# A change to a kernel

A Trainium2 kernel in Tile. Each change is traced through the code before it is run; then its result is given, and at the end why.

## The inputs

From the reference program:

~~~python
D_MODEL = 2048
BATCH = 1
SEQ = 256
DEPTH = 2
HEAD_DIM = 128
ROPE_THETA = 10000.0
BLOCK_Q = 128
EPS = 1e-6
NEG_INF = -1e30
A_HEADS = 8
A_KV_HEADS = 2
IDX_HEADS = 16
IDX_DIM = 128
IDX_TOPK = 256
CONV_CH = 1024
CONV_WIDTH = 31
C_HEADS = 8
N_BRANCH = 3
A_WIDTH = A_HEADS * HEAD_DIM
A_KV_WIDTH = A_KV_HEADS * HEAD_DIM
C_WIDTH = C_HEADS * HEAD_DIM
SPLITS = (A_WIDTH, A_KV_WIDTH, A_KV_WIDTH, A_WIDTH,
          IDX_HEADS * IDX_DIM, IDX_DIM, IDX_HEADS,
          2 * CONV_CH, CONV_CH,
          C_WIDTH, C_WIDTH, C_WIDTH, C_WIDTH,
          N_BRANCH * D_MODEL)
IN_WIDTH = sum(SPLITS)
kernel_name = "hybrid_dsa_conformer_stickbreak_block"
_drawn_inputs = setup_inputs
def setup_inputs(seed: int = 0) -> dict:
    key = jax.random.key(seed)
    ks = jax.random.split(key, 14)
    f32 = jnp.float32
    nrm = lambda k, shape, scale: jax.random.normal(k, shape, f32) * scale
    return {
        "x": nrm(ks[0], (BATCH, SEQ, D_MODEL), 1.0),
        "norm_w": 1.0 + nrm(ks[1], (DEPTH, D_MODEL), 0.02),
        "w_in": nrm(ks[2], (DEPTH, D_MODEL, IN_WIDTH), D_MODEL ** -0.5),
        "conv_w": nrm(ks[3], (DEPTH, CONV_WIDTH, 1, CONV_CH), CONV_WIDTH ** -0.5),
        "conv_b": nrm(ks[4], (DEPTH, CONV_CH), 0.01),
        "conv_ln_w": 1.0 + nrm(ks[5], (DEPTH, CONV_CH), 0.02),
        "conv_ln_b": nrm(ks[6], (DEPTH, CONV_CH), 0.01),
        "w_a_out": nrm(ks[7], (DEPTH, A_WIDTH, D_MODEL), A_WIDTH ** -0.5),
        "w_b_out": nrm(ks[8], (DEPTH, CONV_CH, D_MODEL), CONV_CH ** -0.5),
        "w_c_out": nrm(ks[9], (DEPTH, C_WIDTH, D_MODEL), C_WIDTH ** -0.5),
        "w_out": nrm(ks[10], (DEPTH, D_MODEL, D_MODEL), (2.0 * D_MODEL) ** -0.5),
        "final_norm_w": 1.0 + nrm(ks[11], (D_MODEL,), 0.02),
    }
def setup_inputs(seed=0):
    import zlib
    import numpy as np
    out = dict(_drawn_inputs(seed))
    spreads = {}
    factors = {'norm_w': 4.499, 'conv_b': 8.0, 'conv_ln_w': 8.0, 'conv_ln_b': 8.0, 'final_norm_w': 2.91}
    for name, (base, spread) in spreads.items():
        noise = np.random.default_rng([zlib.crc32(name.encode()), seed]).standard_normal(out[name].shape)
        drawn = base * np.exp(spread * noise) if base else spread * noise
        out[name] = __import__('jax').numpy.asarray(drawn.astype(out[name].dtype))
    for name, factor in factors.items():
        out[name] = (out[name] * factor).astype(out[name].dtype)
    return out
~~~

## The kernel

This version passes the check below. Parts that the changes do not touch are left out, as marked.

~~~python
from contextlib import ExitStack, contextmanager, nullcontext
from functools import partial
import concourse.bass as bass
import concourse.tile as tile
from concourse import mybir
from concourse._compat import with_exitstack
F32 = mybir.dt.float32
F32R = mybir.dt.float32r
AF = mybir.ActivationFunctionType
ALU = mybir.AluOpType
AX = mybir.AxisListType
P = 128
S = 256
NT = S // P
D = 2048
KD = D // P
CW = 1024
KC = CW // P
DEPTH = 2
NH = 8
NIH = 16
# ... lines 22 to 27 stand in the diff
EPS = 1e-6
NEG = -1e30
TAKEN = -3e38
SCALE = float(128 ** -0.5)
WI_SCALE = float(16 ** -0.5 * 128 ** -0.5)
O_QA, O_KA, O_VA, O_ZA = 0, 1024, 1280, 1536
O_QI, O_KI, O_WI = 2560, 4608, 4736
O_UA, O_UG, O_ZB = 4752, 5776, 6800
O_QC, O_KC, O_VC, O_ZC, O_G = 7824, 8848, 9872, 10896, 11920
# ... lines 37 to 41 left out
def trunk(ctx: ExitStack, tc: tile.TileContext, x, w_in, xt, w_a, w_b, w_c, w_out,
# ... lines 43 to 45 left out
    wp = ctx.enter_context(tc.tile_pool(name="weights", bufs=1))
    sp = ctx.enter_context(tc.tile_pool(name="slots", bufs=1))
    tp = ctx.enter_context(tc.tile_pool(name="temps", bufs=1))
    dp = ctx.enter_context(tc.tile_pool(name="scratch", bufs=1, space=bass.MemoryType.DRAM))
    ap = ctx.enter_context(tc.tile_pool(name="acc", bufs=2, space=bass.MemoryType.PSUM))
    mp = ctx.enter_context(tc.tile_pool(name="mm", bufs=2, space=bass.MemoryType.PSUM))
# ... lines 52 to 59 stand in the diff
    eps = cp.tile([P, 1], F32, name="eps")
    nc.vector.memset(eps, EPS)
    ident = cst[:, C_ID:C_ID + P]
    upper = cst[:, C_UP:C_UP + P]
# ... lines 64 to 68 left out
    cos1, sin1 = cst[:, C_COS:C_COS + S], cst[:, C_SIN:C_SIN + S]
    cos2, sin2 = heads(cos1, 2), heads(sin1, 2)
    uid = [0]
    def nm(s):
# ... lines 73 to 79 stand in the diff
        return b[k // KC][:, k % KC, :]
    def parts(n):
        return [slot(F32R).rearrange("p (k w) t -> p k w t", w=2) for _ in range(n // 4)]
    class Lazy(list):
        def __init__(self, n, make):
            super().__init__([None] * n)
            self.make = make
        def __getitem__(self, i):
            if super().__getitem__(i) is None:
                self[i] = self.make()
            return super().__getitem__(i)
    def part(b, i, k, n=1, ts=slice(0, S)):
        return b[k // 4][:, k % 4:k % 4 + n, i, ts]
    def hi(b, k, n=1, ts=slice(0, S)):
        return part(b, 0, k, n, ts)
    def lo(b, k, n=1, ts=slice(0, S)):
        return part(b, 1, k, n, ts)
    def split_at(b, k, n, src, ts=slice(0, S)):
        split(hi(b, k, n, ts), lo(b, k, n, ts), src)
    def mm_tile():
        return mp.tile([P, 1024], F32, tag="mm", name=nm("mm"))
    def acc_tile():
        return ap.tile([P, 512], F32, tag="acc", bufs=4, name=nm("acc"))
    def t4():
        return tp.tile([P, 1024], F32, tag="t4", bufs=4, name=nm("t4"))
    def ev():
        return tp.tile([P, 512], F32, tag="ev", bufs=3, name=nm("ev"))
    def small(w=16, bufs=8):
        return tp.tile([P, w], F32, tag=f"sm{w}", bufs=bufs, name=nm("sm"))
    waiting = []
    count = [0]
    stages = []
    def advance(e):
        try:
            e[1] = count[0] + next(e[0])
        except StopIteration:
            stages.remove(e)
# ... lines 117 to 123 stand in the diff
            try:
                e[0] = count[0] + next(e[1])
            except StopIteration:
                pending.remove(e)
    def settle():
        while pending:
            step_on(pending[0])
    def background(mm):
        while pending and pending[0][0] <= count[0]:
# ... lines 133 to 139 stand in the diff
        stages.append([gen, 0])
    def finish():
        while stages:
            advance(stages[0])
    hold = [False]
    def drain(after):
# ... lines 146 to 159 stand in the diff
    newest = [None]
# ... lines 161 to 167 stand in the diff
        with tc.high_priority():
            o = 0
            for c0, c in segs:
                src = w[k0 * P:(k0 + kn) * P, c0:c0 + c].rearrange("(k p) c -> p k c", p=P)
                if count[0] == 1:
# ... lines 173 to 184 left out
    def high(u):
        with tc.high_priority():
            newest_parts[0] = nc.scalar.copy(u[1], u[0])
    def low(u):
        with tc.high_priority():
            newest_parts[1] = sub = nc.vector.tensor_sub(u[2], u[0], u[1].bitcast(F32))
        drain(sub)
# ... lines 192 to 196 left out
    def mult(o, lhsT, rhs, start, stop):
        newest[0] = nc.tensor.matmul(o, lhsT, rhs, start=start, stop=stop, skip_group_check=True)
        return newest[0]
    def chunk_T(w, c0, n, act, nk):
        nf = n // P
        acc = [acc_tile() for _ in range(nf)]
        ku = min(8, 1024 // n)
        for k0 in range(0, nk, ku):
# ... lines 205 to 231 left out
    def turned(srcs, use, later=LATER, tmp=None):
        n = len(srcs)
        if tmp is None:
            tmp = tp.tile([P, n * 512], F32, tag="zt", bufs=1, name=nm("zt"))
        c = srcs[0].shape[1]
        z = away([v.rearrange("p (k e) -> p k e", e=P) for v in srcs], tmp[:, :n * c])
        def rest():
            y = tp.tile([P, n * 512], F32, tag="zy", bufs=1, name=nm("zy"))
            y = y[:, :n * c].rearrange("p (u k i) -> p u k i", u=n * 4, i=32)
            back(z, y)
            yield later - 2
            yield from use(y)
        pending.append([count[0] + 2, rest()])
    def by_feature(y):
        return y.rearrange("p u k i -> p k u i")
    def blocks(v):
        return v.rearrange("p k (u i) -> p k u i", i=32)
    def chunk_F(w, c0, act, nk, use, later=LATER):
        turned(chunk_N(w, [(c0, 512)], act, nk), use, later)
# ... lines 251 to 261 left out
    def chunk_first(act, units, accs=None, ks=(0, KD)):
        acc = accs or token_accs()
        for k0 in range(*ks, 2):
# ... lines 265 to 277 left out
    def token_products(accs, n, w_, act, k0, ku, nk, ts):
        for i, j in ((0, 0), (1, 0), (0, 1)):
            for t, acc in zip(ts, accs):
                for k in range(ku):
                    a = part(act, i, k0 + k, 1, slice(t * P, (t + 1) * P))[:, 0, :]
                    mm = mult(acc[:, :n], a, w_[j][:, k, :], k0 + k == 0 and i == 0 and j == 0,
                              k0 + k == nk - 1 and j == 1)
        return mm
    def token_accs():
        return [acc_tile() for _ in range(NT)]
    def wide_accs():
        mm = mm_tile()
        return [mm[:, t * 512:(t + 1) * 512] for t in range(NT)]
    def chunk_N(w, segs, act, nk, ku=2, accs=None, ks=None):
        n = sum(c for _, c in segs)
        if accs is None:
            accs = token_accs()
# ... lines 295 to 350 stand in the diff
            buf = small(8)[:, :4 * w_]
        m, r, a, b = (buf[:, i * w_:(i + 1) * w_] for i in range(4))
        with tc.high_priority(offset=URGENT):
            nc.scalar.activation(r, ssum, AF.Sqrt, scale=1.0 / n, bias=eps)
            nc.vector.tensor_scalar(m, ssum, 1.0 / n, EPS, op0=ALU.mult, op1=ALU.add)
            nc.vector.reciprocal(r, r)
            nc.vector.tensor_mul(a, r, r)
            nc.vector.scalar_tensor_tensor(b, m, -0.5, a, op0=ALU.mult, op1=ALU.mult)
            nc.vector.scalar_tensor_tensor(r, b, 1.5, r, op0=ALU.add, op1=ALU.mult)
        return r
# ... lines 361 to 365 left out
        with tc.high_priority(offset=URGENT):
# ... lines 367 to 371 left out
    def split(h, l, src):
        nc.scalar.copy(h, src)
        nc.vector.tensor_sub(l, src, h.bitcast(F32))
    def pair(n):
        return tuple(tp.tile([P, n], F32R, tag=t, bufs=1, name=nm(t)) for t in ("ph", "pl"))
# ... lines 377 to 387 left out
    def rope(acc, *dsts):
# ... lines 389 to 391 left out
        with tc.high_priority():
# ... lines 393 to 398 left out
            for dst in dsts:
                two = isinstance(dst, tuple)
                e = o + (dst[0] if two else dst).shape[2]
                if two:
                    nc.vector.tensor_add(a3[:, :, o:e], a3[:, :, o:e], s3[:, :, o:e])
                    split(*dst, a3[:, :, o:e])
                else:
                    nc.vector.tensor_add(dst, a3[:, :, o:e], s3[:, :, o:e])
                o = e
    def sigmoid_of(y):
# ... lines 409 to 425 stand in the diff
        if q == 0:
            nc.vector.tensor_scalar(o, yT[:, c, 0:S], wq, pr[:, P_CB + c:P_CB + c + 1], op0=ALU.mult, op1=ALU.add)
        else:
            nc.vector.scalar_tensor_tensor(o, yT[:, c, q:q + S], wq, o, op0=ALU.mult, op1=ALU.add)
    def x_squares(xc, ssq, q, ts, offset=URGENT):
        n = xc[0].shape[-1]
        sq = ev()
        with tc.high_priority(offset=offset):
# ... lines 434 to 443 left out
        with tc.high_priority(offset=URGENT):
# ... lines 445 to 447 left out
    def next_x():
        return Lazy(KD // KC, slot), Lazy(KD // 4, lambda: parts(4)[0])
    xn = next_x()
    def load_x(k, n=2):
        with tc.high_priority(offset=URGENT), queued():
            first[0] = nc.sync.dma_start(xn[0][k // KC][:, k % KC:k % KC + n, :], xt[:, C_ID + k * S:C_ID + (k + n) * S].rearrange("p (k t) -> p k t", t=S))
    with tc.high_priority(offset=URGENT), queued():
        first[0] = nc.sync.dma_start(x0n, xt[:, :C_ID + S])
    load_x(1, 1)
    ssq = None
    for layer in range(DEPTH):
# ... lines 459 to 463 left out
        hx = parts(KD)
# ... lines 465 to 467 left out
        with tc.manual_schedule(engines={nc.vector.engine}), ExitStack() as order:
            def scale_x(i):
# ... lines 470 to 473 left out
                else:
                    for j in range(2):
                        nc.vector.scalar_tensor_tensor(xs[:, j, :], x_at(k + j), nw[:, k + j:k + j + 1], rb,
                                                       op0=ALU.mult, op1=ALU.mult)
                nc.scalar.copy(hi(hx, k, 2), xs)
            def low_x(i):
                k = i * 2
                xs = xT[k // KC][:, k % KC:k % KC + 2, :]
# ... lines 482 to 488 stand in the diff
            sgs = [ev() for _ in range(2)]
            def follow(k0):
                u = k0 // 2 - (layer == 0)
# ... lines 492 to 508 left out
            def load(n=1):
                for _ in range(n):
                    if todo:
                        loaded.append(load_unit(w, *todo.pop(0)))
            def convert(n=1):
                for _ in range(n):
                    if loaded:
                        u = loaded.pop(0)
                        high(u)
                        low(u)
                        ready.append(u)
# ... lines 520 to 611 left out
            def early(k0):
# ... lines 613 to 616 left out
            def start_1(k0):
                if k0 == 6:
                    state["r"] = rsqrt_mean(ssq_total(ssq), D)
                    state["dg"] = diag_cols(state["r"])
                return advance_units(k0)
# ... lines 622 to 629 stand in the diff
                    if units is follow:
                        order.close()
                    chunk_first(ux, units, both[c], r_)
            else:
                order.close()
                ga, ua = both = token_accs(), token_accs()
# ... lines 636 to 642 left out
        yT = sp.tile([P, KC, S + PAD], F32, tag="yT", bufs=1, name=nm("yT"))
        nc.vector.memset(yT[:, :, 0:PAD], 0.0)
        cv = slot()
        def taps(j, yT=yT, cv=cv, pr=pr):
# ... lines 647 to 651 left out
            while ops:
                n = 1 + (len(waiting) % 3 > 0)
                waiting.append([4, ops[:n]])
                ops = ops[n:]
        def use_u(j, y, yT=yT):
# ... lines 657 to 675 left out
        ks = slot(F32R)
# ... lines 677 to 780 left out
        def index(qi=qi, ki=ki, wi=wi, bias=bias, indexed=indexed):
# ... lines 782 to 812 left out
        qcT = slot()
        def use_q(h, y, qcT=qcT):
# ... lines 815 to 819 left out
        def attend(t, cs, qaT=qaT, roped=roped, kaT=kaT, qk=qk, va=va, bias=bias, attended=attended):
# ... lines 821 to 823 left out
            while True:
                wait = roped.get(cs[-1] * 4, count[0]) + (3 if t else 12) - count[0]
# ... lines 826 to 887 left out
        ga = parts(KC)
# ... lines 889 to 901 left out
        stuck = []
        def stick(h0, stuck=stuck, qcT=qcT, kcT=kcT, vcr=vcr, diag=diag):
# ... lines 904 to 915 left out
            for h in range(4):
                nc.tensor.matmul(pss[h // 2][:, 512 + h % 2 * P:512 + (h % 2 + 1) * P], kcT[:, h0 + h, P:S],
                                 qcT[:, h0 + h, P:S], start=True, stop=True)
            pairs = []
# ... lines 920 to 926 stand in the diff
                nc.vector.scalar_tensor_tensor(lb[:, :768], ps[:, :768], 0.0, nk[:, :768],
                                               op0=ALU.min, op1=ALU.subtract)
                nc.vector.scalar_tensor_tensor(nk[:, :768], ps[:, :768], 0.0, nk[:, :768],
                                               op0=ALU.max, op1=ALU.add)
# ... lines 931 to 973 left out
            stuck.extend([h0 // 4] * NT)
            yield 1
        def sticks(stick=stick):
            for h0 in range(0, NH, 4):
# ... lines 978 to 984 stand in the diff
        def summed_parts(ps, vs):
# ... lines 986 to 1081 stand in the diff
            if layer == 0:
                nc.sync.dma_start(xc, xin[:, :, c0:c0 + n])
            else:
                nc.sync.dma_start(xc, x1[:, :, c0:c0 + n].rearrange("t p d -> p t d"))
            return xc
        def emit_x(xc, accs, q, c0, ts):
            n = xc.shape[-1]
            with tc.high_priority(offset=URGENT):
                for a_, t in zip(accs, ts):
                    nc.vector.tensor_add(xc[:, t, :], a_, xc[:, t, :])
            if last:
                sq = ev()
# ... lines 1094 to 1100 stand in the diff
                       t4() if q == 1 else None)
        def store_x(xc, c0):
# ... lines 1103 to 1145 stand in the diff
        with tc.high_priority(offset=URGENT):
            nc.vector.reduce_sum(known, ssq[:, :, :3], axis=AX.X)
            nc.vector.tensor_scalar(half, known, -0.5 / D, -0.5 * EPS, op0=ALU.mult, op1=ALU.add)
# ... lines 1149 to 1155 stand in the diff
            unit(w_out[layer], KC + k0, 2, [(c0, n)], dst=(oh[k0 // 4][:, ks, :], ol[k0 // 4][:, ks, :]))
        for t in range(NT):
            m, r, b = (small(1) for _ in range(3))
            kn, hf, ss = known[:, t:t + 1], half[:, t:t + 1], ssq[:, t, 3:4]
# ... lines 1160 to 1163 left out
            else:
                token_products([accs[t]], n, (oh[0], ol[0]), mx, KC, 4, KD, [t])
                token_products([accs[t]], n, (oh[1], ol[1]), mx, KC + 4, 2, KD - 2, [t])
                with tc.high_priority(offset=URGENT):
# ... lines 1168 to 1174 stand in the diff
                            mult(pt[:, :256], part(mx, i, KD - 2 + k, 1, slice(t * P, (t + 1) * P))[:, 0, :],
                                 v[1][:, 2 + k, js], q == 0 and k == 0, q == 2 and k == 1)
                    with tc.high_priority(offset=URGENT):
# ... lines 1178 to 1188 stand in the diff
                nc.vector.reciprocal(r, r)
                nc.vector.tensor_scalar(b, r, r, m, op0=ALU.mult, op1=ALU.mult)
                nc.vector.scalar_tensor_tensor(r, b, 1.5, r, op0=ALU.add, op1=ALU.mult)
                for j0, j1, eng in ((0, 256, nc.sync), (1536, D, nc.scalar), (256, 896, nc.sync), (896, 1536, nc.sync)):
                    js = slice(j0, j1)
# ... lines 1194 to 1215 left out
def kernel(x, norm_w, w_in, conv_w, conv_b, conv_ln_w, conv_ln_b, w_a_out, w_b_out, w_c_out, w_out,
# ... lines 1217 to 1225 left out
    ins = {
        "x": np.asarray(x).reshape(S, D), "w_in": w_in,
        "xt": np.concatenate([col(norm_w, KD).reshape(P, -1),
# ... lines 1229 to 1235 stand in the diff
        arrays[f"in_{name}_dram"] = a
        args.append(nc.dram_tensor(f"in_{name}_dram", a.shape, mybir.dt.from_np(a.dtype), kind="ExternalInput").ap())
    args.append(nc.dram_tensor("out_0_dram", (S, D), F32, kind="ExternalOutput").ap())
# ... lines 1239 to 1242 left out
~~~

## The check

Each version is built for the chip and then run in the instruction-level simulator with its race detector on. The run must end, and the outputs must be finite and agree with the reference within bounds. A version can fail by a data race, a semaphore race, a deadlock, NaN or inf, wrong values, a read of memory that it has not written, or a refusal by the build. The simulator fills memory that was never written with NaN and refuses most reads of bytes that still belong to an earlier tile. Tile gives a tile its slot at its first write; tiles of one tag take their slots in the order in which the code first writes them, while other ready work may be reordered; a deadlock over slots is found when the kernel is built.

## Change 1, to the kernel above

~~~diff
--- before.py
+++ after.py
@@ -22,6 +22,9 @@
 TOPK = 64
 TAPS = 31
 PRE = 2
+RAWS = 5
+PARTS = 2
+LOADS = 4
 LATER = 10
 URGENT = 10 ** 6
 PAD = TAPS - 1
@@ -52,8 +55,11 @@
     cst = cp.tile([P, C_END], F32, name="cst")
     xin = x.rearrange("(t p) d -> p t d", p=P)
     first = [None]
+    fixed = [False]
+    def issue_after(ins):
+        return nullcontext() if fixed[0] else tc.issue_after(ins)
     def queued():
-        return tc.issue_after(first[0].ins) if first[0] is not None else nullcontext()
+        return issue_after(first[0].ins) if first[0] is not None else nullcontext()
     x0n = cp.tile([P, C_ID + S], F32, name="x0n")
     idle = tp.tile([P, P], F32, tag="dg", bufs=1, name="idle")
     nc.vector.memset(idle, 0.0)
@@ -73,7 +79,7 @@
         uid[0] += 1
         return f"{s}_{uid[0]}"
     def slot(dt=F32):
-        return sp.tile([P, KC, S], dt, tag="s8", bufs=12, name=nm("s8"))
+        return sp.tile([P, KC, S], dt, tag="s8", bufs=13, name=nm("s8"))
     def big():
         return [slot(), slot()]
     def at(b, k):
@@ -117,7 +123,7 @@
     pending = []
     @contextmanager
     def behind():
-        with tc.high_priority(), tc.issue_after(newest_parts[0].ins), tc.issue_after(newest_parts[1].ins):
+        with tc.high_priority(), issue_after(newest_parts[0].ins), issue_after(newest_parts[1].ins):
             yield
     def step_on(e):
         with behind():
@@ -133,7 +139,7 @@
             step_on(pending[0])
         for e in stages[:2]:
             if e[1] <= count[0]:
-                with tc.issue_after(mm.ins):
+                with issue_after(mm.ins):
                     advance(e)
                 break
     def start(gen):
@@ -146,14 +152,14 @@
         if hold[0]:
             return
         while waiting and waiting[0][0] <= 0:
-            with tc.issue_after(after.ins):
+            with issue_after(after.ins):
                 for f in waiting.pop(0)[1]:
                     f()
             break
         for it in waiting:
             it[0] -= 1
     def flush():
-        with tc.issue_after(newest_parts[1].ins):
+        with issue_after(newest_parts[1].ins):
             while waiting:
                 for f in waiting.pop(0)[1]:
                     f()
@@ -161,7 +167,7 @@
     newest_parts = [None, None]
     def load_unit(w, k0, kn, segs, dst=None):
         n = sum(c for _, c in segs)
-        raw = wp.tile([P, kn, n], F32, tag="raw", bufs=4, name=nm("raw"))
+        raw = wp.tile([P, kn, n], F32, tag="raw", bufs=RAWS, name=nm("raw"))
         if dst is None:
             dst = (wp.tile([P, kn, n], F32R, tag=t, bufs=3, name=nm(t)) for t in ("wh", "wl"))
         count[0] += 1
@@ -295,56 +301,159 @@
         for k0 in range(*(ks or (0, nk)), ku):
             background(token_products(accs, n, unit(w, k0, ku, segs), act, k0, ku, nk, range(NT)))
         return accs
-    def seven(w, c0, act, sums, banks):
-        X, Y, Z, W = banks
-        raw = {}
-        keep = slot().rearrange("p (k a) t -> p k (a t)", a=2)
-        V, R5, U1, U2 = (keep[:, i, :] for i in range(4))
-        def fetch(*names):
-            for b in names:
-                k, n = ((0, 0), (0, 1), (1, 0), (1, 1))[("B11", "B12", "B21", "B22").index(b)]
-                raw[b] = slot().rearrange("p (k a) t -> p k (a t)", a=2)
-                src = w[k * 512:(k + 1) * 512, c0 + n * 512:c0 + (n + 1) * 512].rearrange("(k p) c -> p k c", p=P)
-                with tc.high_priority():
-                    nc.sync.dma_start(raw[b], src)
-        def minus(dst, a, b):
-            with tc.high_priority():
-                nc.vector.tensor_sub(raw[dst], raw[a], raw[b])
-        def product(b, a, k0, t, bank, start):
-            ts = slice(t * P, (t + 1) * P)
+    def pieces(n):
+        v = tp.tile([P, 512], F32R, tag="ev", bufs=3, name=nm("ev"))
+        return v[:, :n], v[:, 256:256 + n]
+    class Step:
+        def __init__(self, load, mm, cost=1.0, late=False):
+            self.load, self.mm, self.cost, self.late = load, mm, cost, late
+            self.raw = self.parts = None
+            self.events = []
+        def at(self, offset, f, early=False):
+            self.events.append((offset, early, f))
+            return self
+    def source(w, k0, kn, c0, n=512):
+        return w[k0 * P:(k0 + kn) * P, c0:c0 + n].rearrange("(k p) c -> p k c", p=P)
+    def raw_unit(w, k0, c0):
+        raw = wp.tile([P, 2, 512], F32, tag="raw", bufs=RAWS, name=nm("raw"))
+        nc.sync.dma_start(raw, source(w, k0, 2, c0))
+        return raw
+    def plain(w, k0, c0, act, banks, start, stop, nk=2):
+        st = Step(lambda: raw_unit(w, k0, c0), None)
+        def mm(w_):
+            for i, j in ((0, 0), (1, 0), (0, 1)):
+                for t, bank in enumerate(banks()):
+                    for k in range(2):
+                        a = part(act, i, k0 + k, 1, slice(t * P, (t + 1) * P))[:, 0, :]
+                        m = mult(bank, a, w_[j][:, k, :], start and i + j + k == 0, stop and j == 1 and k == 1)
+            return m
+        st.mm = mm
+        return st
+    def once(make):
+        kept = []
+        def get():
+            if not kept:
+                kept.append(make())
+            return kept[0]
+        return get
+    def chunk_steps(w, c0, act, nk, done, banks=None, ks=None, delay=1):
+        banks = once(banks or token_accs)
+        ks = ks or range(0, nk, 2)
+        steps = [plain(w, k0, c0, act, banks, k0 == ks[0], k0 == ks[-1]) for k0 in ks]
+        steps[-1].at(delay, lambda: done(banks()))
+        return steps
+    class Seven:
+        def __init__(self, w, c0, act, sums, added=()):
+            self.banks = banks = {}
+            self.steps = {}
+            def bank(n):
+                if n not in banks:
+                    banks[n] = acc_tile()
+                return banks[n]
+            self.bank = bank
+            def block(k, n, h):
+                return source(w, k * 4 + h * 2, 2, c0 + n * 512)
+            twos = {}
+            def two(h):
+                g = "pl" if h else "ph"
+                twos[h] = tp.tile([P, 1024], F32, tag=g, bufs=1, name=nm(g)).rearrange("p (k c) -> p k c", k=2)
+                nc.sync.dma_start(twos[h], block(0, 1, h))
+            def more(h, k, n):
+                nc.gpsimd.dma_start(twos[h], block(k, n, h), accum_op=ALU.add)
+            fourth = {}
+            def four(h):
+                fourth[h] = raw_unit(w, 4 + h * 2, c0 + 512)
+            def plus(h):
+                nc.vector.tensor_add(twos[h], twos[h], fourth[h])
+            third = {}
+            def three(h):
+                third[h] = wp.tile([P, 2, 512], F32, tag="raw", bufs=RAWS, name=nm("raw"))
+                nc.sync.dma_start(third[h], block(0, 1, h))
+            def and_more(h):
+                nc.gpsimd.dma_start(third[h], block(1, 1, h), accum_op=ALU.add)
+            def product(name, a, k0, t, to, start, load, late=False):
+                for h in range(2):
+                    def mm(w_, h=h):
+                        for i, j in ((0, 0), (1, 0), (0, 1)):
+                            for k in range(2):
+                                m = mult(bank(to), part(a, i, k0 + h * 2 + k, 1, slice(t * P, (t + 1) * P))[:, 0, :],
+                                         w_[j][:, k, :], start and h + i + j + k == 0, False)
+                        return m
+                    self.steps[name, h] = Step(partial(load, h), mm, 0.5, late)
+            def unit_of(k, n):
+                return lambda h: raw_unit(w, k * 4 + h * 2, c0 + n * 512)
+            product("M1", act, 0, 0, "X", True, unit_of(0, 0))
+            product("M5", sums, 4, 1, "W", True, lambda h: twos[h], True)
+            product("M6", sums, 0, 0, "Y", False, lambda h: twos[h], True)
+            product("M2", act, 4, 0, "X", False, unit_of(1, 0))
+            product("M7", sums, 0, 1, "Y", False, lambda h: third[h], True)
+            product("M3", sums, 4, 0, "Z", False, unit_of(1, 1))
+            product("M4", act, 4, 1, "Y", False, lambda h: twos[h], True)
             for h in range(2):
-                u = (raw[b][:, h * 2:h * 2 + 2, :],
-                     *(wp.tile([P, 2, 512], F32R, tag=g, bufs=3, name=nm(g)) for g in ("wh", "wl")))
-                count[0] += 0.5
-                high(u)
-                low(u)
-                for i, j in ((0, 0), (1, 0), (0, 1)):
-                    for k in range(2):
-                        mm = mult(bank, part(a, i, k0 + h * 2 + k, 1, ts)[:, 0, :], u[1 + j][:, k, :],
-                                  start and h + i + j + k == 0, False)
-                background(mm)
-                yield
-        def steps():
-            yield from product("B11", act, 0, 0, X, True)
-            with tc.high_priority():
-                nc.scalar.copy(V, X)
-                minus("B12", "B12", "B11")
-            yield from product("B12", sums, 4, 1, Z, True)
-            with tc.high_priority():
-                nc.vector.tensor_add(R5, Z, V)
-            minus("B12", "B22", "B12")
-            yield from product("B12", sums, 0, 0, Y, True)
-            with tc.high_priority():
-                nc.vector.tensor_add(U1, Y, V)
-            yield from product("B21", act, 4, 0, X, False)
-            minus("B11", "B12", "B11")
-            yield from product("B11", sums, 0, 1, Y, False)
-            with tc.high_priority():
-                nc.vector.tensor_add(U2, Y, V)
-            minus("B21", "B21", "B12")
-            yield from product("B21", act, 4, 1, W, True)
-            yield from product("B22", sums, 4, 0, Z, False)
-        return fetch, steps(), {(0, 1): U2, (1, 0): U1, (1, 1): R5}
+                st = self.steps
+                st["M5", h].at(-PARTS - 8, partial(two, h), True)
+                st["M5", h].at(-PARTS - 5, partial(more, h, 0, 0), True)
+                if "M6" in added:
+                    st["M6", h].at(-PARTS - 5, partial(four, h), True)
+                    st["M6", h].at(-PARTS, partial(plus, h), True)
+                else:
+                    st["M5", h].at(-PARTS + 1, partial(more, h, 1, 1), True)
+                st["M6", h].at(-PARTS + 1, partial(more, h, 1, 0), True)
+                st["M7", h].at(-PARTS - 7, partial(three, h), True)
+                st["M7", h].at(-PARTS - 4, partial(and_more, h), True)
+            st["M1", 1].at(1, lambda: nc.scalar.copy(bank("Y"), bank("X")))
+            held = once(ev)
+            st["M5", 1].at(1, lambda: nc.scalar.copy(held(), bank("W")))
+            st["M6", 1].at(1, lambda: nc.vector.tensor_sub(bank("Z"), held(), bank("Y")))
+            st["M7", 1].at(1, lambda: nc.vector.tensor_sub(bank("W"), held(), bank("Y")))
+        def __getitem__(self, key):
+            return self.steps[key]
+    def gather(spec, **named):
+        lists = {n: list(v) for n, v in named.items() if isinstance(v, list)}
+        out = []
+        for word in spec.split():
+            n, _, many = word.partition("*")
+            if n in lists:
+                for _ in range(int(many or 1)):
+                    out.append(lists[n].pop(0))
+            else:
+                g, p = n.split(".")
+                out += [named[g][p, h] for h in range(2)] if len(p) == 2 else [named[g][p[:2], "ab".index(p[2])]]
+        assert not any(lists.values()), {n: len(v) for n, v in lists.items()}
+        return out
+    def run(steps, extra=()):
+        n = len(steps)
+        events = {}
+        for i, st in enumerate(steps):
+            for off, early, f in st.events:
+                events.setdefault((max(i + off, -PARTS), early), []).append(f)
+        steps = [*steps, *extra]
+        got = 0
+        for s in range(-PARTS, n):
+            for f in events.pop((s, True), ()):
+                f()
+            while got < len(steps) and got <= s + PARTS + LOADS:
+                if not steps[got].late:
+                    steps[got].raw = steps[got].load()
+                got += 1
+            if s + PARTS < len(steps):
+                st = steps[s + PARTS]
+                if st.raw is None:
+                    st.raw = st.load()
+                st.parts = (st.raw, *(wp.tile([P, 2, 512], F32R, tag=t, bufs=3, name=nm(t)) for t in ("wh", "wl")))
+                high(st.parts)
+                low(st.parts)
+            if s < 0:
+                continue
+            count[0] += steps[s].cost
+            mm = steps[s].mm(steps[s].parts[1:])
+            for f in events.pop((s, False), ()):
+                f()
+            background(mm)
+        for key in sorted(events):
+            for f in events[key]:
+                f()
+        return [st.parts for st in steps[n:]]
     def rsqrt_mean(ssum, n, buf=None):
         w_ = ssum.shape[-1]
         if buf is None:
@@ -409,17 +518,18 @@
         sg = t4().rearrange("p (u k i) -> p u k i", k=4, i=32)
         nc.scalar.activation(sg, y, AF.Sigmoid)
         return sg
+    def gate_use(k, o, b, done, y):
+        sg = sigmoid_of(y)
+        yield 1
+        while (done() if done is not None else False):
+            advance(stages[0])
+        nc.vector.tensor_mul(y, y, sg)
+        nc.vector.tensor_mul(y, y, blocks(o[:, k:k + 4, :]).rearrange("p k u i -> p u k i"))
+        split(blocks(hi(b, k, 4)), blocks(lo(b, k, 4)), by_feature(y))
     def gate(c0, o, b, w, hx, done=None):
-        def use(k, y):
-            sg = sigmoid_of(y)
-            yield 1
-            while done is not None and done.count(k // 4) < NT:
-                advance(stages[0])
-            nc.vector.tensor_mul(y, y, sg)
-            nc.vector.tensor_mul(y, y, blocks(o[:, k:k + 4, :]).rearrange("p k u i -> p u k i"))
-            split(blocks(hi(b, k, 4)), blocks(lo(b, k, 4)), by_feature(y))
         for k in range(0, KC, 4):
-            chunk_F(w, c0 + k * P, hx, KD, partial(use, k), LATER + 2 if k else LATER - 1)
+            chunk_F(w, c0 + k * P, hx, KD, partial(gate_use, k, o, b, (lambda k=k: done.count(k // 4) < NT) if done is not None else None),
+                    LATER + 2 if k else LATER - 1)
     def tap(yT, cv, pr, c, q):
         wq = pr[:, P_CW + c * TAPS + q:P_CW + c * TAPS + q + 1]
         o = cv[:, c, :]
@@ -482,7 +592,7 @@
                 nc.vector.tensor_sub(lo(hx, k, 2), xs, hi(hx, k, 2).bitcast(F32))
             def spread(dg):
                 rps = mm_tile()
-                with tc.high_priority(offset=URGENT), tc.issue_after(newest[0].ins):
+                with tc.high_priority(offset=URGENT), issue_after(newest[0].ins):
                     for i, v in enumerate(dg):
                         nc.tensor.matmul(rps[:, :S], ones_r, v, start=i == 0, stop=i == 1)
                 nc.scalar.copy(rb, rps[:, :S])
@@ -622,8 +732,8 @@
             if layer == 0:
                 order.enter_context(tc.manual_schedule(engines={nc.scalar.engine, nc.tensor.engine}))
             else:
-                load(PRE)
-                convert(PRE)
+                ready += early_parts
+                del todo[:PRE]
             if layer == 0:
                 ga, ua = both = token_accs(), token_accs()
                 for units, (c, *r_) in zip((start_0, early, start_0, follow), runs):
@@ -920,7 +1030,7 @@
             for ps in pss:
                 nk, lb = t4(), t4()
                 ab = nc.scalar.activation(nk[:, :768], ps[:, :768], AF.Abs)
-                with tc.issue_after(ab.ins):
+                with issue_after(ab.ins):
                     nc.scalar.preload_act_table_set("natural_log_exp_and_others")
                 nc.scalar.activation(nk[:, :768], nk[:, :768], AF.Exp, scale=-1.0)
                 nc.scalar.activation(nk[:, :768], nk[:, :768], AF.Ln, bias=1.0)
@@ -978,7 +1088,7 @@
                 yield from stick(h0)
         start(sticks())
         def mean_parts(v):
-            h, l = pair(S)
+            h, l = pieces(S)
             nc.scalar.activation(h, v, AF.Copy, scale=1.0 / CW)
             nc.vector.scalar_tensor_tensor(l, v, 1.0 / CW, h.bitcast(F32), op0=ALU.mult, op1=ALU.subtract)
             return h, l
@@ -986,96 +1096,90 @@
             for i, v in enumerate(vs):
                 nc.tensor.matmul(ps, ones_r, v, start=i == 0, stop=i == 1)
         def conv_norm(cv=cv, pr=pr):
-            work = t4()
-            red = [work[:, i * S:(i + 1) * S] for i in range(4)]
+            yT = sp.tile([P, KC, S + PAD], F32, tag="yT", bufs=1, name=nm("yT")).rearrange("p k t -> p (k t)")
+            red = [yT[:, i * S:(i + 1) * S] for i in range(4)]
             sums = red[2:]
             for i in range(2):
                 nc.vector.tensor_reduce(red[i], cv[:, i * 4:i * 4 + 4, :].rearrange("p c t -> p t c"), op=ALU.add, axis=AX.X)
+                yield 1
             nc.vector.tensor_add(red[0], red[0], red[1])
             vs = mean_parts(red[0])
             yield 3
             ps = mm_tile()
             summed_parts(ps[:, :S], vs)
+            yield 1
             for i in range(2):
                 cs = cv[:, i * 4:i * 4 + 4, :]
                 nc.vector.tensor_sub(cs, cs, heads(ps[:, :S], 4))
                 sq = t4()
                 nc.scalar.activation(sq.rearrange("p (c t) -> p c t", c=4), cs, AF.Square)
+                yield 1
                 nc.vector.tensor_reduce(sums[i], sq.rearrange("p (c t) -> p t c", c=4), op=ALU.add, axis=AX.X)
+                yield 1
             nc.vector.tensor_add(sums[0], sums[0], sums[1])
             vs = mean_parts(sums[0])
-            yield 6
+            yield 4
             ps = mm_tile()
             summed_parts(ps[:, :S], vs)
-            r = rsqrt_mean(ps[:, :S], 1, t4())
+            yield 1
+            r = rsqrt_mean(ps[:, :S], 1, yT[:, 4 * S:8 * S])
+            yield 1
             for i in range(2):
                 cs = cv[:, i * 4:i * 4 + 4, :]
                 nc.vector.tensor_mul(cs, cs, heads(r, 4))
+                yield 1
                 sg = t4()
                 for c in range(4):
                     cc = i * 4 + c
                     lw, lb = pr[:, P_LW + cc:P_LW + cc + 1], pr[:, P_LB + cc:P_LB + cc + 1]
                     nc.scalar.activation(sg[:, c * S:(c + 1) * S], cs[:, c, :], AF.Sigmoid, bias=lb, scale=lw)
                     nc.vector.tensor_scalar(cs[:, c, :], cs[:, c, :], lw, lb, op0=ALU.mult, op1=ALU.add)
+                yield 1
                 nc.vector.tensor_mul(cs, cs, sg.rearrange("p (c t) -> p c t", c=4))
-        mg = [v.rearrange("p a b -> p (a b)").rearrange("p (j t d) -> p j t d", j=2, t=NT) for v in big()]
+                yield 1
+        mgs = Lazy(2, lambda: slot().rearrange("p a b -> p (a b)").rearrange("p (j t d) -> p j t d", j=2, t=NT))
+        def mg(j, t, mgs=mgs):
+            return mgs[j // 2][:, j % 2, t, :]
         mx = Lazy(KD // 4, lambda: parts(4)[0])
         mf = Lazy(1, slot)
-        def use_m(j, y):
+        def use_m(j, y, mx=mx, mf=mf):
             split(blocks(hi(mx, j * 4, 4)), blocks(lo(mx, j * 4, 4)), by_feature(y))
             if j < 2:
                 nc.scalar.copy(blocks(mf[0][:, j * 4:j * 4 + 4, :]), by_feature(y))
-            if j == 1:
-                yield 1
-                (a11, a12), (a21, a22) = ([mf[0][:, i * 4:i * 4 + 4, t * P:(t + 1) * P] for i in range(2)] for t in range(NT))
-                nc.vector.tensor_add(a22, a21, a22)
-                nc.vector.tensor_sub(a21, a11, a21)
-                nc.vector.tensor_sub(a11, a22, a11)
-                nc.vector.tensor_sub(a12, a12, a11)
             yield 0
-        for b in (0, 2, 1):
-            gx = ga if b == 0 else gc if b == 2 else gb
-            for j in range(4):
-                if b == 0 and j == 3:
-                    gc = parts(KC)
-                    gate(O_ZC, qcT, gc, w, hx, stuck)
-                if b == 2 and j == 2:
-                    flush()
-                    start(conv_norm())
-                if b == 2 and j == 3:
-                    finish()
-                    gb = parts(KC)
-                    gate(O_ZB, cv, gb, w, hx)
-                g = chunk_N(w, [(O_G + b * D + j * 512, 512)], hx, KD)
-                sg = [ev() for _ in range(NT)]
-                with tc.high_priority():
-                    for t in range(NT):
-                        nc.scalar.activation(sg[t], g[t], AF.Sigmoid)
-                if j == 0:
-                    settle()
-                y = chunk_N((w_a, w_b, w_c)[b][layer], [(j * 512, 512)], gx, KC)
-                with tc.high_priority():
-                    for t in range(NT):
-                        dst = mg[j // 2][:, j % 2, t, :]
-                        if b == 0:
-                            nc.vector.tensor_mul(dst, y[t], sg[t])
-                        else:
-                            nc.vector.tensor_mul(sg[t], y[t], sg[t])
-                            nc.vector.tensor_add(dst, dst, sg[t])
-                if b == 1:
-                    turned([mg[j // 2][:, j % 2, t, :] for t in range(NT)], partial(use_m, j), LATER - 1)
+        def gated(g, sg):
+            for t in range(NT):
+                nc.scalar.activation(sg[t], g[t], AF.Sigmoid)
+        def merge(b, j, y, sg):
+            for t in range(NT):
+                dst = mg(j, t)
+                if b == 0:
+                    nc.vector.tensor_mul(dst, y[t], sg[t])
+                else:
+                    nc.vector.tensor_mul(sg[t], y[t], sg[t])
+                    nc.vector.tensor_add(dst, dst, sg[t])
+        for j in range(4):
+            if j == 2:
+                gc = parts(KC)
+                gate(O_ZC, qcT, gc, w, hx, stuck)
+            g = chunk_N(w, [(O_G + j * 512, 512)], hx, KD)
+            sg = [ev() for _ in range(NT)]
+            with tc.high_priority():
+                gated(g, sg)
+            if j == 0:
+                settle()
+            y = chunk_N(w_a[layer], [(j * 512, 512)], ga, KC)
+            with tc.high_priority():
+                merge(0, j, y, sg)
         last = layer == DEPTH - 1
         warm_sqrt()
         if last:
             ssq = small(8).rearrange("p (t j) -> p t j", t=NT)
-            xf = [slot(), slot()]
-            xfr = [v.rearrange("p a b -> p (a b)") for v in xf]
-            fw = slot()
-            fwr = fw.rearrange("p a b -> p (a b)")
-            nc.sync.dma_start(fwr, fnw.partition_broadcast(P))
+            xfr = Lazy(NT, lambda: slot().rearrange("p a b -> p (a b)"))
+            fwl = Lazy(1, lambda: slot().rearrange("p a b -> p (a b)"))
         else:
             ssq = small(8).rearrange("p (t j) -> p t j", t=NT)
-            xn = (big(), parts(KD))
+            xn = next_x()
         nwn = cst[:, C_NW + (DEPTH - 1) * KD:C_NW + DEPTH * KD]
         def residual(c0, n):
             xc = t4()[:, :NT * n].rearrange("p (t d) -> p t d", t=NT)
@@ -1094,7 +1198,7 @@
                 for t in ts:
                     with tc.high_priority(offset=URGENT):
                         nc.scalar.activation(sq[:, :n], xc[:, t, :], AF.Square, accum_out=ssq[:, t, q:q + 1])
-                    nc.vector.tensor_mul(xfr[t][:, c0:c0 + n], xc[:, t, :], fwr[:, c0:c0 + n])
+                    nc.vector.tensor_mul(xfr[t][:, c0:c0 + n], xc[:, t, :], fwl[0][:, c0:c0 + n])
             else:
                 x_squares([xc[:, t, :] for t in ts], ssq, q, ts)
                 turned([xc[:, t, :] for t in ts], partial(x_parts_F, xn, c0 // P, nwn), LATER - 2 + (q == 3),
@@ -1103,43 +1207,114 @@
             if not last:
                 n = xc.shape[-1]
                 nc.scalar.dma_start(x1[:, :, c0:c0 + n].rearrange("t p d -> p t d"), xc)
+        def differences(x8, sums, ks):
+            h = len(ks)
+            (a11, a12), (a21, a22) = ([x8[i][:, :, t * P:(t + 1) * P] for i in range(2)] for t in range(NT))
+            nc.vector.tensor_sub(a22, a21, a22)
+            nc.vector.tensor_sub(a21, a11, a21)
+            nc.vector.tensor_sub(a11, a22, a11)
+            nc.vector.tensor_add(a12, a12, a11)
+            for i in range(2):
+                split_at(sums, i * 4 + ks[0], h, x8[i])
         sums = parts(KC)
-        with tc.high_priority():
-            for i in range(0, KC, 4):
-                split_at(sums, i, 4, mf[0][:, i:i + 4, :])
-        wo = w_out[layer]
+        for ks in ((0, 1), (2, 3)):
+            x8 = t4().rearrange("p (k t) -> p k t", t=S)
+            for i in range(2):
+                nc.vector.tensor_add(x8[:, i * 2:i * 2 + 2, :], hi(hx, i * 4 + ks[0], 2).bitcast(F32), lo(hx, i * 4 + ks[0], 2).bitcast(F32))
+            differences([x8[:, i * 2:i * 2 + 2, :] for i in range(2)], sums, ks)
+        gb = Lazy(KC // 4, lambda: parts(4)[0])
+        wc, wb, wo = w_c[layer], w_b[layer], w_out[layer]
+        held = {}
+        def keep_gate(b, j, g):
+            sg = held[b, j] = t4().rearrange("p (t d) -> p t d", t=NT)
+            gated(g, [sg[:, t, :] for t in range(NT)])
+        def merged(b, j, y):
+            sg = held.pop((b, j))
+            merge(b, j, y, [sg[:, t, :] for t in range(NT)])
+            if b == 1:
+                turned([mg(j, t) for t in range(NT)], partial(use_m, j), LATER - 3)
+        kept_x, acc3 = {}, once(lambda: [mm_tile()[:, :512] for _ in range(NT)])
+        def output(q, banks, k0):
+            if last and q == 3:
+                return [plain(wo, k, q * 512, mx, acc3, k == 0, False) for k in range(0, KC, 2)]
+            def finished():
+                xc = kept_x.pop(q)
+                emit_x(xc, banks(), q, q * 512, list(range(NT)))
+                store_x(xc, q * 512)
+            def ask():
+                kept_x[q] = residual(q * 512, 512)
+            banks = once(banks or wide_accs)
+            steps = [plain(wo, k, q * 512, mx, banks, k == 0, k == KD - 2) for k in range(k0, KD, 2)]
+            steps[-1].at(1, finished).at(-4, ask)
+            return steps
+        def gates(b, j, added=()):
+            c0 = O_G + b * D + j * 512
+            g = Seven(w, c0, hx, sums, added)
+            rest = [[plain(w, k0, c0 + i * 512, hx, lambda i=i: [g.bank(v) for v in ("XY", "ZW")[i]], False, k0 == KD - 2)
+                     for k0 in range(KC, KD, 2)] for i in range(2)]
+            for i in range(2):
+                rest[i][-1].at(1, lambda i=i: keep_gate(b, j + i, [g.bank(v) for v in ("XY", "ZW")[i]]))
+            return g, rest[0], rest[1]
+        def products(b, wy, j, gx):
+            return chunk_steps(wy, j * 512, gx, KC, partial(merged, b, j), wide_accs)
+        def gate_steps(c0, o, b, done):
+            out = []
+            for k in range(0, KC, 4):
+                def use(y, k=k):
+                    return gate_use(k, o, b, done, y)
+                out += chunk_steps(w, c0 + k * P, hx, KD, lambda a, use=use, k=k: turned(a, use, LATER + 2 if k else LATER - 1))
+            return out
+        def norm():
+            flush()
+            start(conv_norm())
         p0 = 0 if last else 2
-        X, W, Z, Y = (acc_tile() for _ in range(4))
-        banks = X, Y, Z, W
-        fetch, subs, extra = seven(wo, p0 * 512, mx, sums, banks)
-        fetch("B11", "B12")
-        later_blocks = [("B22",), ("B21",)]
-        acc = {p0: [X, W], p0 + 1: [Z, Y], 2 - p0: wide_accs(), 3 - p0: wide_accs()}
-        done = [0]
-        def stretch(q, k0, k1):
-            for k in range(k0, k1, 2):
-                chunk_N(wo, [(q * 512, 512)], mx, KD, accs=acc[q], ks=(k, k + 2))
-                done[0] += 1
-                if done[0] % 2 and later_blocks:
-                    fetch(*later_blocks.pop(0))
-                if done[0] >= (1 if last else 2):
-                    next(subs, None)
-        def finished(q):
-            c0 = q * 512
-            xc = residual(c0, 512)
-            with tc.high_priority():
-                for t in range(NT):
-                    if (q - p0, t) in extra:
-                        nc.vector.tensor_add(xc[:, t, :], xc[:, t, :], extra[q - p0, t])
-            emit_x(xc, acc[q], q, c0, list(range(NT)))
-            store_x(xc, c0)
+        osums = Lazy(2, lambda: parts(4)[0])
+        def output_sums():
+            x8 = mf[0]
+            for ks in ((0, 1), (2, 3)):
+                differences([x8[:, i * 4 + ks[0]:i * 4 + ks[0] + 2, :] for i in range(2)], osums, ks)
+        g2, c2, d2 = gates(2, 0, ("M6",))
+        h2, e2, f2 = gates(2, 2)
+        g1, c1, d1 = gates(1, 0)
+        h1, e1, f1 = gates(1, 2)
+        y2, y1 = ([products(b, wy, j, gx) for j in range(4)] for b, wy, gx in ((2, wc, gc), (1, wb, gb)))
+        zb = gate_steps(O_ZB, cv, gb, lambda: bool(stages))
+        zb[0].at(-24, norm)
+        y1[3][0].at(0, output_sums)
+        if last:
+            y1[3][1].at(0, lambda: nc.sync.dma_start(fwl[0], fnw.partition_broadcast(P)))
+        o = Seven(wo, p0 * 512, mx, osums)
+        qs = {}
+        for q in range(4):
+            own = q in (p0, p0 + 1)
+            banks = (lambda v: lambda: [o.bank(n) for n in v])("ZW" if q - p0 else "XY") if own else None
+            qs[q] = output(q, banks, KC if own else 0)
+        rest = "g.M7 g.M3a g.M3b d g.M4a d g.M4b d*2 c*4"
+        woven = "g.M1a y g.M1b y g.M5a y g.M5b y g.M6a y g.M6b y g.M2a y g.M2b y " + rest
+        steps = gather("g.M1 g.M5 g.M6 g.M2 " + rest, g=g2, c=c2, d=d2)
+        steps += gather(woven, g=h2, y=y2[0] + y2[1], c=e2, d=f2)
+        steps += zb
+        steps += gather(woven, g=g1, y=y2[2] + y2[3], c=c1, d=d1)
+        steps += gather(woven, g=h1, y=y1[0] + y1[1], c=e1, d=f1)
+        steps += y1[2] + y1[3]
         c, d = 2 - p0, 3 - p0
-        stretch(c, 0, KD - 4)
-        stretch(d, 0, KC if last else KD - 4)
-        for q in (c, p0, p0 + 1) if last else (c, d, p0, p0 + 1):
-            stretch(q, KC if q in (p0, p0 + 1) else KD - 4, KD)
-            finished(q)
-        assert next(subs, None) is None
+        if last:
+            steps += qs[c][:6] + gather(
+                "g.M1 g.M5 g.M2 c*2 g.M6 d*4 g.M7 g.M3a g.M3b f g.M4a f g.M4b f*2 e*4",
+                g=o, c=qs[c][6:], d=qs[d], e=qs[p0], f=qs[p0 + 1])
+        else:
+            steps += qs[c][:4] + qs[d][:4] + gather(
+                "g.M1a c g.M1b c g.M5a d g.M5b d g.M6a c g.M6b c g.M2a d g.M2b d g.M7 g.M3a g.M3b f g.M4a f g.M4b f*2 e*4",
+                g=o, c=qs[c][4:], d=qs[d][4:], e=qs[p0], f=qs[p0 + 1])
+        extra = []
+        if not last:
+            extra = [plain(w_in[layer + 1], k0, O_UG, None, None, False, False) for k0 in range(0, 2 * PRE, 2)]
+        order = ExitStack()
+        order.enter_context(tc.manual_schedule(engines={e.engine for e in (nc.vector, nc.scalar, nc.tensor, nc.sync, nc.gpsimd)}))
+        fixed[0] = True
+        early_parts = run(steps, extra)
+        fixed[0] = False
+        order.close()
         if not last:
             continue
         known, half = small(2), small(2)
@@ -1149,7 +1324,7 @@
             nc.vector.tensor_scalar(known, known, 1.0 / D, EPS, op0=ALU.mult, op1=ALU.add)
         c0, n = 1536, 512
         xc = residual(c0, n)
-        accs = acc[3]
+        accs = acc3()
         oh, ol = ([slot(F32R).rearrange("p (k a) t -> p k (a t)", a=2) for _ in range(2)] for _ in range(2))
         for k0 in range(0, KC, 2):
             ks = slice(k0 % 4, k0 % 4 + 2)
@@ -1168,7 +1343,7 @@
                     nc.vector.tensor_add(xc[:, t, :], accs[t], xc[:, t, :])
                 sa, kn, hf = (small(1) for _ in range(3))
                 sq = ev()
-                for j, (pt, s_) in enumerate(((acc_tile(), sa), (mm_tile(), ss))):
+                for j, (pt, s_) in enumerate(((acc_tile(), sa), (acc_tile(), ss))):
                     js = slice(j * 256, (j + 1) * 256)
                     for q, (i, v) in enumerate(((0, oh), (1, oh), (0, ol))):
                         for k in range(2):
@@ -1178,11 +1353,11 @@
                         nc.vector.tensor_add(xc[:, t, js], pt[:, :256], xc[:, t, js])
                         nc.scalar.activation(sq[:, js], xc[:, t, js], AF.Square, accum_out=s_)
                         if j == 0:
-                            nc.vector.tensor_mul(xfr[t][:, c0:c0 + 256], xc[:, t, js], fwr[:, c0:c0 + 256])
+                            nc.vector.tensor_mul(xfr[t][:, c0:c0 + 256], xc[:, t, js], fwl[0][:, c0:c0 + 256])
                 with tc.high_priority(offset=URGENT):
                     nc.vector.tensor_scalar(kn, sa, 1.0 / D, known[:, t:t + 1], op0=ALU.mult, op1=ALU.add)
                     nc.vector.tensor_scalar(hf, sa, -0.5 / D, half[:, t:t + 1], op0=ALU.mult, op1=ALU.add)
-                    nc.vector.tensor_mul(xfr[t][:, c0 + 256:D], xc[:, t, js], fwr[:, c0 + 256:D])
+                    nc.vector.tensor_mul(xfr[t][:, c0 + 256:D], xc[:, t, js], fwl[0][:, c0 + 256:D])
             with tc.high_priority(offset=URGENT):
                 nc.scalar.activation(r, ss, AF.Sqrt, scale=1.0 / D, bias=kn)
                 nc.vector.tensor_scalar(m, ss, -0.5 / D, hf, op0=ALU.mult, op1=ALU.add)
@@ -1229,7 +1404,8 @@
                               np.asarray(x).reshape(S, KD, P).transpose(2, 1, 0).reshape(P, -1)], axis=1), "w_a": w_a_out, "w_b": w_b_out, "w_c": w_c_out,
         "w_out": w_out, "fnw": final_norm_w, "consts": _constants(col(norm_w, KD), params),
     }
-    nc = _bacc.Bacc("TRN2", target_bir_lowering=False, num_devices=1)
+    nc = _bacc.Bacc("TRN2", target_bir_lowering=False, num_devices=1,
+                     dynamic_dma_scratch_size=4096)
     arrays, args = {}, []
     for name, a in ins.items():
         a = np.ascontiguousarray(a)
~~~

### Trace

1. Hunks, in order.
 - Constants RAWS=5, PARTS=2, LOADS=4. `issue_after` becomes a no-op while `fixed[0]` holds.
 - Tag `s8` goes 12 to 13, `raw` 4 to 5.
 - `seven` is replaced by `Step`, `Seven`, `gather`, `run`. Tags: `raw`, `ph`/`pl`, `wh`/`wl`, `ev`; four `acc` banks X, Y, Z, W.
 - `gate_use` is split out. Layer 1 takes `early_parts`.
 - `conv_norm` works in a fresh `yT` tile, with more yields.
 - `mg`, `xfr`, `fwl`, `gb`, `osums` are lazy. Branches 2 and 1 and the output product go through one step list in fixed engine order.
 - Tail: second `pt` becomes `acc_tile()`. DMA scratch is set to 4096.

2. Is the seven-product algebra right? `differences` leaves S(0,t0)=A21-A22-A11, S(0,t1)=A11-A21, S(4,t0)=A12+A21-A22-A11, S(4,t1)=A21-A22. `twos` is B11+B12 for M5, plus B22 for M6, plus B21 for M4; `third` is B12+B22.
 X = A11B11+A12B21. Y = A11B11+M6+M7+M4, which reduces to A21B11+A22B21. Z = M5-(A11B11+M6)+M3 reduces to A11B12+A12B22. W = M5-(A11B11+M6+M7) reduces to A21B12+A22B22. Banks "XY" and "ZW" are the two columns, t0 first, so all four match.

3. Are bank copies taken at the right step? M1b+1 copies X to Y before M2 touches X in every word list. M6b+1 forms Z before M7. M7b+1 falls after M3a's matmul; the next write to Y is M4a and to W the first `d`/`f`, both after M3b. `tensor_sub(bank("Z"), held(), bank("Y"))` has one PSUM input, fp32 output: legal.

4. Y and Z never receive `start=True`; are their written bits set? The Trainium skill's PSUM page says engine writes leave the bits alone, and a matmul without the first flag adds only where the bit is set. The previous tenants of the four `acc` slots are `chunk_N`, `chunk_steps` or `Seven` outputs 512 columns wide on 128 partitions, so a full-width matmul has set every bit. Before g2, j=3 alone allocates four such tiles. The seed is therefore accumulated onto. W is started by M5, then overwritten, bits still set.

5. Do word lists consume everything? Rest uses d: 1+1+2=4, c=4; woven has y 8 times, equal to two products of four steps. Last layer: c 6+2, d 4, f 1+1+2, e 4. Layer 0: c 4+4, d 4+4. The assert holds.

6. Can `raw` with five slots lock the sync queue? For g2, at s=-2 both `four` tiles and M1a, M1b are live: 4. Converting step 0 leaves 3; `three(0)` makes 4; converting step 1 leaves 3; `three(1)` and M2a make 5. At s=1 M2b needs a sixth, and sync waits. `plus(0)` at s=2 frees `four[0]`; it needs only DMAs already queued and M5a's conversion, so it proceeds. In general at most two thirds and two fours can be held for later steps, below 5, so the next conversion's source is already loaded.

7. `twos` under bufs=1: g2 has 22 steps with M4b at 15, converted at 13; h2's `two(0)` comes at step 16 and `two(1)` at 18. The add for M6 comes one step after M5's conversion when no `added`; with it, `plus` runs early at M6-2, ahead of the conversion. B21 is added at M6-1. All closed. `wh`/`wl` live at s, s+1, s+2: three, equal to bufs.

8. Are lazily made `mx` parts written before their matmuls? Let y1[3][0] be index 0 at count c. `use_m(2)` is queued there; `back` runs at c+2, use at c+7, which is index 7. The matmul with k0=8 is index 8 in the last layer: written in time, by one step. `use_m(3)` is queued at c+4, but only `pending[0]` is stepped, so it starts at c+7 and its use falls at c+12. Last layer: index 9 is c+9, six half-cost steps bring index 15 to c+12, and k0=12 is index 16. Again in time by one step. Layer 0 reaches k0=12 at index 21, later still.

9. `mf` is read at y1[3][0]. `use_m(1)` is queued at h1 index 17 and needs about 7 counts, while more than 14 pass. `gb` is written about 13 counts after zb; y1 starts 30 steps later. `while done(): advance(stages[0])` completes `conv_norm` first.

10. `s8` slots: at zb hx 4, sums 2, gc 2, mg 2, cv 1, gb 2 = 13. In h1 hx 4, sums 2, mg 2, gb 2, mx 2, mf 1 = 13. Layer 0 end: mx 4, osums 2, next x 6 = 12. Tail: mx 4, osums 2, xfr 2, fw 1, oh/ol 4 = 13. These are upper counts, and 13 slots are enough.

11. `mm` tiles: woven products hold one and `conv_norm` one. In the last layer `finished` for q=2 is emitted after M6a; `acc3` takes both tiles only at the first d. The tail's `pt` therefore moves to `acc`. `t4`: two kept gates, a gate sigmoid and one conv tile make 4.

12. Space: `s8` adds 8192 bytes, `raw` 4096, total 12288. The Trainium skill's SBUF page gives a 16 KiB scratch; 4096 returns 12288. The former width of `ph`/`pl` depends on left-out lines. The accumulating DMAs issue from gpsimd, the engine that permits them, and each has 256 runs.

13. `early_parts`: extras are converted at s+2 up to n+1, two entries matching `del todo[:PRE]`; that `todo` begins with `O_UG` lies in left-out lines.

14. No fault is established. The riskiest access is the k0=12 read of `mx` in the last layer, closed by `background(mm)` at index 15 with count c+12. What remains open is the `ph`/`pl` size and a slot order in hidden lines. The forecast is a pass.

Verdict before the run: it passes the check (chance of passing: 77 in 100).

### Result

The version passed the check.

## Why change 1 passed

A near version read memory that it had not written, or went out of bounds:

~~~text
RuntimeError: Attempt to read data for sbuf tensor s8_3010_16367 (id: 2724) accessed memory that's potentially conflicting with
  - s8_2511_13835 (line 82, id: 2262)
~~~

From that version to this one:

~~~diff
--- before.py
+++ after.py
@@ -1233,5 +1233,5 @@
             merge(b, j, y, [sg[:, t, :] for t in range(NT)])
             if b == 1:
-                turned([mg(j, t) for t in range(NT)], partial(use_m, j), LATER - 1)
+                turned([mg(j, t) for t in range(NT)], partial(use_m, j), LATER - 3)
         kept_x, acc3 = {}, once(lambda: [mm_tile()[:, :512] for _ in range(NT)])
         def output(q, banks, k0):
~~~

The tightest margin is the lazily made third part of `mx` in the last layer. `merged` fires at `y1[3][0]`, index 0 with count c, and queues `use_m(2)`. `turned` runs `back` at c+2 and the use `later - 2` counts on, so `LATER - 3` gives c+7. `background(mm)` writes the part after index 7's matmuls. Indices 1 to 3 finish `y1[3]`, and `qs[c][:6]` takes k0 = 0 to 10 at indices 4 to 9, so k0=8 reads the part at index 8, one step later.

With `LATER - 1` the use falls at c+9, after that read. `part(mx, ...)` then makes an `s8` tile with no write traced before the matmul. That is the shape of the message: a read of `s8_3010_16367` on bytes potentially conflicting with `s8_2511_13835`. That this pair is the `mx` part and the slot's earlier tenant is likely, since the message names no variable.

The next part also passes by one step: `use_m(3)` starts at c+7 and writes at c+12, index 15, before k0=12 at index 16. The old delay would give c+16. The deciding rule, that a step's operand must be written earlier in traced order, comes from the code and the message.

On a chip. No chip run of this version is shown, and a pass in the simulator leaves that open.

The trace in hindsight. The forecast was right, and step 8 decided it: its c+7 against index 8, and c+12 against index 16, recount correctly, and the near version fails when the first of them slips to c+9.
Step 9 is false in "`use_m(1)` is queued at h1 index 17": the last `y` of `woven` is index 15, so it is queued at 16. Its "y1 starts 30 steps later" is also off: M1a of h1 comes first, so 31. Both conclusions stand.
Steps 12 and 13 leaned on left-out lines for the `ph`/`pl` width and the head of `todo`. The pass settles that the build finds space, and that the slot order does not deadlock.

To carry over. When a producer is a delayed callback counted in step costs and its consumer sits in a hand-woven fixed list, convert both to list indices for each layer's order, half-cost steps and the head-only queue included, and check that each lazily made part is written before its first read.
